# A change to a kernel

A Trainium2 kernel in raw Bass. Each change is traced through the code before it is run; then its result is given, and at the end why.

## The inputs

From the reference program:

~~~python
D_MODEL = 1024
BATCH = 1
SEQ = 256
DEPTH = 2
D_MIX = D_MODEL
HEAD_DIM = 64
A_HEADS = 6
A_DIM = A_HEADS * HEAD_DIM
IDX_HEADS = 4
IDX_DIM = 64
TOPK_MAX = 256
Q_BLOCK = 128
B_HEADS = 6
B_DK = 64
B_DV = 64
B_DIM = B_HEADS * B_DV
HGRN_CHUNK = 64
C_GROUPS = 4
C_DIM = D_MIX - A_DIM - B_DIM
C_GROUP_DIM = C_DIM // C_GROUPS
C_CHUNK = 128
ROPE_THETA = 10000.0
F_DENSE = 2816
N_EXPERTS = 8
TOP_K = 2
F_EXPERT = 3584
N_DENSE = (DEPTH + 1) // 2
N_MOE = DEPTH // 2
EPS = 1e-6
IN_WIDTHS = (A_DIM, HEAD_DIM, HEAD_DIM, IDX_HEADS * IDX_DIM, IDX_DIM, IDX_HEADS, B_HEADS * B_DK, B_HEADS * B_DK, B_HEADS * B_DV, B_HEADS * B_DV, 2 * C_DIM)
IN_DIM = sum(IN_WIDTHS)
N_MEM = 256
SC_WIDTH = D_MODEL // 2
SC_GROUPS = 8
CONV_K = 3
POOL_WIDTH = D_MODEL // 2
POOL_WINDOWS = (2, 4, 8, 16)
POOL_GROUP = POOL_WIDTH // len(POOL_WINDOWS)
EVEN_IN = 3 * SC_WIDTH + POOL_WIDTH
EVEN_MIX = SC_WIDTH + POOL_WIDTH
ML_HEADS = 4
ML_HEAD_DIM = 128
ML_WIDTH = ML_HEADS * ML_HEAD_DIM
def setup_inputs(seed=0):
    out = dict(first_inputs(seed))
    for name, value in second_inputs(seed + 1).items():
        if name != "x":
            out[name + "_2"] = value
    return out
def setup_inputs(seed=0):
    import zlib
    import numpy as np
    out = dict(_drawn_inputs(seed))
    spreads = {}
    factors = {'hgrn_out_norm': 4.284,
     'gmlp_vnorm_g': 5.027,
     'gmlp_vnorm_b': 3.792,
     'gmlp_b_s': 6.053,
     'norm_xattn_g_2': 8.0,
     'mem_norm_g_2': 5.849,
     'od_q_norm_g_2': 8.0,
     'od_kv_norm_g_2': 8.0,
     'od_ml_norm_g_2': 3.313}
    for name, (base, spread) in spreads.items():
        noise = np.random.default_rng([zlib.crc32(name.encode()), seed]).standard_normal(out[name].shape)
        drawn = base * np.exp(spread * noise) if base else spread * noise
        out[name] = __import__('jax').numpy.asarray(drawn.astype(out[name].dtype))
    for name, factor in factors.items():
        out[name] = (out[name] * factor).astype(out[name].dtype)
    return out
~~~

## The kernel

This version passes the check below. Parts that the changes do not touch are left out, as marked.

~~~python
from contextlib import ExitStack
import numpy as np
import concourse.bass as bass
from concourse import mybir
F32 = mybir.dt.float32
R32 = mybir.dt.float32r
I32 = mybir.dt.int32
U8 = mybir.dt.uint8
ALU = mybir.AluOpType
ACT = mybir.ActivationFunctionType
AX = mybir.AxisListType.X
P = 128
S = 256
# ... lines 14 to 26 left out
QKW = NOPE + ROPE_W
# ... lines 28 to 32 left out
RING = 6
# ... lines 34 to 61 left out
def chain(eng, sem):
    done = [0]
    def step(ins):
        done[0] += 1
        ins.then_inc(sem, 1)
        eng.wait_ge(sem, done[0])
    return step
def signal(eng, ins, sem, value):
    ins.then_inc(sem, 1)
    eng.wait_ge(sem, value)
# ... lines 72 to 74 left out
    at, before = 0, {}
    for name, times in events.items():
        before[name] = at
# ... lines 78 to 96 left out
def gemm_jobs(core, view, col, w, k, release, early=None):
# ... lines 98 to 112 left out
def start_job(core, sp, j):
    loads, _ = core.jobs[j]
    for off, k, w, src in loads:
        dst = core.ring[:, j % RING, off:off + k * (w[0] if isinstance(w, tuple) else w)]
        sp.dma_start(dst.rearrange('p (k w) -> p k w', k=k), src).then_inc(core.landed[j % RING], 16)
def wait_job(core, pe, j):
    pe.wait_ge(core.landed[j % RING], LOAD * (j // RING + 1))
def proj(core, name, src, waits, tiles, hi, ready=None, beside=None):
    st = dict(kind='proj', name=name, src=src, waits=waits, ready=ready, tiles=[], hi=hi, s0=core.n_split,
# ... lines 122 to 125 left out
    for view, col, w, k, ksrc, layout, evac, dst in tiles:
# ... lines 127 to 129 left out
        jobs = [(j, k0, kk, core.n_split + i) for i, (j, k0, kk) in enumerate(jobs)]
        core.n_split += len(jobs)
        st['tiles'].append(dict(t=t, jobs=jobs, w=w, k=k, ksrc=ksrc, layout=layout, evac=evac, dst=dst))
# ... lines 133 to 136 left out
def proj_pe(c, pe, st):
# ... lines 138 to 141 left out
    for tl in st['tiles']:
# ... lines 143 to 146 left out
        for j, k0, kk, s in tl['jobs']:
            pe.wait_ge(c.s['proj_lo'], s + 1)
            wh, wl = (chunks(x, kk, w) for x in (st['hi'][(s - st['s0']) % len(st['hi'])], c.ring[:, j % RING, :]))
# ... lines 150 to 172 left out
def proj_out(c, tl, half):
    w = tl['w']
    bank = c.pb[4 + 2 * (tl['t'] % 2) + half]
    if tl['layout'] == 'tok':
        return bank[:, 0:w], tl['dst'](half)
    n = w // (2 * P)
    return bank[:, 0:n * S].rearrange('p (u t) -> p u t', u=n), tl['dst'](half * n, n)
def proj_split_act(c, act, st, j, kk, w, s):
    wait_job(c, act, j)
    H = len(st['hi'])
    if s - H >= st['s0']:
# ... lines 184 to 186 left out
    act.activation(r32(st['hi'][(s - st['s0']) % H][:, 0:n]), c.ring[:, j % RING, 0:n], ACT.Copy)\
       .then_inc(c.s['proj_hi'], 1)
def proj_split_dve(c, dve, st, j, kk, w, s):
# ... lines 190 to 192 left out
    dve.tensor_tensor(r32(words), words, high(st['hi'][(s - st['s0']) % len(st['hi'])][:, 0:n]), ALU.subtract)\
       .then_inc(c.s['proj_lo'], 1)
def first_split(c, eng, st, i):
    if st is None:
        return
    if st['kind'] == 'ffn':
        (ffn_hi if eng is c.act else ffn_lo)(c, eng, st, i, 0, 0)
    else:
        j, k0, kk, s = [x for tl in st['tiles'] for x in tl['jobs']][i]
        w = st['tiles'][0]['w']
        (proj_split_act if eng is c.act else proj_split_dve)(c, eng, st, j, kk, w, s)
def proj_act(c, act, st):
    for sem, v in st['waits']:
        act.wait_ge(c.s[sem], v)
    def evacuate(tl):
        if tl['evac'] == 'copy':
            act.wait_ge(c.s['proj_done'], 2 * tl['t'] + 1)
            src, dst = proj_out(c, tl, 0)
            act.activation(dst, src, ACT.Copy).then_inc(c.s['proj_evac_a'], 1)
    before = None
    for tl in st['tiles']:
        for j, k0, kk, s in tl['jobs']:
            if s >= st['s0'] + st['presplit']:
# ... lines 216 to 220 left out
        before = tl
    evacuate(before)
def proj_dve(c, dve, st):
    def evacuate(tl):
        t, w = tl['t'], tl['w']
        if tl['evac'] == 'copy':
            dve.wait_ge(c.s['proj_done'], 2 * t + 2)
            src, dst = proj_out(c, tl, 1)
            dve.tensor_copy(dst, src).then_inc(c.s['proj_evac_b'], 1)
            return
        for half in range(2):
            dve.wait_ge(c.s['proj_done'], 2 * t + 1 + half)
            src, dst = proj_out(c, tl, half)
            if tl['evac'] == 'add':
                signal(dve, dve.tensor_tensor(dst, src, dst, ALU.add), c.s['proj_evac_' + 'ab'[half]], t + 1)
            else:
                tmp = c.tmp[:, 0:w]
                gate = c.grow[:, 0, tl['evac']:tl['evac'] + w]
                signal(dve, dve.tensor_tensor(tmp, src, gate, ALU.mult), c.s['proj_evac_' + 'ab'[half]], t + 1)
                c.vstep(dve.tensor_tensor(dst, dst, tmp, ALU.add))
    before = None
    for tl in st['tiles']:
        for j, k0, kk, s in tl['jobs']:
            if s >= st['s0'] + st['presplit']:
# ... lines 245 to 251 left out
        before = tl
# ... lines 253 to 259 left out
def norm_act(c, act, st):
# ... lines 261 to 275 left out
    for j in range(4):
        act.wait_ge(c.s['norm_turned'], 4 * k + j + 1)
        for i in range(2):
            kc = 2 * j + i
            scale, shift = st['scale'](kc), st['shift'](kc) if st['shift'] else 0.0
            o = act.activation(r32(c.hT[:, kc, :]), c.pb[j][:, i * S:i * S + S],
                               ACT.Identity if st['shift'] else ACT.Copy, bias=shift, scale=scale)
# ... lines 283 to 294 left out
        dve.tensor_scalar(c.xn[:, n, :], st['src'][:, n, :], c.rstd[:, n:n + 1], None, ALU.mult)\
# ... lines 296 to 382 left out
def ffn_sp(c, sp, st):
# ... lines 384 to 408 left out
    with sp.Fori(1, (steps - 1) // 2) as it:
        for r in (1, 0):
            i = it * 2 + (2 - r)
            for q, back in ((0, 0), (1, 0), (2, 1)):
                sp.wait_ge(c.s['ffn_gu' if q < 2 else 'ffn_down'], i * 2 + (base - 2 - 2 * back))
                par = (r + back) % 2
                ffn_load(c, sp, st, q, i - back, (j0 + 3 * par + q) % RING)
# ... lines 416 to 420 left out
def ffn_ada_sp(c, sp, st, i):
    for a, part, k in ffn_ada_parts(i):
# ... lines 423 to 426 left out
        for h, src in enumerate(ada_source(c, st['ada'], part, k)):
# ... lines 428 to 435 left out
def ffn_loop(eng, st, body):
# ... lines 437 to 443 left out
    with eng.Fori(1, steps // 2) as it:
# ... lines 445 to 449 left out
def split_hi(c, act, st, q, r, m, hi, landed, sem):
    slot = ffn_slot(st, q, r)
    landed(q, r, m)
    act.activation(r32(hi[slot]), c.ring[:, slot, :], ACT.Copy).then_inc(sem, 1)
# ... lines 454 to 523 left out
def ffn_act(c, act, st):
# ... lines 525 to 531 left out
    def copyT(n, m):
        act.wait_ge(c.s[f'ffn_turned{n}'], m + (steps * k + 1))
        act.activation(r32(c.faT[:, n, :, :]), c.pb[6 + n][:, 0:2 * P].rearrange('p (a t) -> p a t', a=2),
                       ACT.Copy).then_inc(c.s[f'ffn_T_hi{n}'], 1)
# ... lines 536 to 599 left out
def ada_job(core, layer, part, k):
    loads = [(i * D, 1, D, a.unsqueeze(1)) for i, a in enumerate(ada_source(core, layer, part, k))]
# ... lines 602 to 604 left out
def ada_add(c, dve, layer, part, k, w):
    n = ada_number(layer, part, k)
    if k == 0:
        if n:
            dve.wait_ge(c.s['ada_folded'], n // KD)
        ins = dve.tensor_scalar(c.ada[:, :], w, c.condT[:, k:k + 1], None, ALU.mult)
    else:
        dve.wait_ge(c.s['ada_sum'], n)
        ins = dve.scalar_tensor_tensor(c.ada[:, :], w, c.condT[:, k:k + 1], c.ada[:, :], ALU.mult, ALU.add)
    ins.then_inc(c.s['ada_sum'], 1)
# ... lines 615 to 622 left out
def ada_fold_rows_pe(c, pe, layer, banks):
    pe.wait_ge(c.s['ada_sum'], ada_number(layer, 2, KD))
    for i, bank in enumerate(banks):
        mm = pe.matmul(bank, c.ones[:, 0:P], c.ada[:, i * 512:i * 512 + 512], start=True, stop=True)
    mm.then_inc(c.s['ada_folded'], 1)
def ada_cols_dve(c, dve, layer, part, src):
# ... lines 629 to 631 left out
    signal(dve, dve.tensor_tensor(c.modC[:, lo:lo + 16], src, c.col2[:, bias:bias + 16], ALU.add),
# ... lines 633 to 636 left out
def ada_rows_dve(c, dve, layer, banks):
    dve.wait_ge(c.s['gate_bias'], 32 * (layer + 1))
    dve.wait_ge(c.s['ada_folded'], 3 * layer + 3)
    for i, bank in enumerate(banks):
        row = c.grow[:, i // 2, (i % 2) * 512:(i % 2) * 512 + 512]
        dve.tensor_tensor(row, row, bank, ALU.add).then_inc(c.s['ada_rows'], 1)
def gate_rows(c, act, layer):
    for g, vec in enumerate(ADA_PARTS[2]):
        act.dma_start(c.grow[:, g, :], c.t['b_ada'][layer:layer + 1, vec * D:vec * D + D]
                      .partition_broadcast(P)).then_inc(c.s['gate_bias'], 16)
def ada_dve(c, dve, st):
    dve.wait_ge(c.s['cond_ready'], 1)
    for i, j in enumerate(st['own']):
# ... lines 650 to 656 left out
def setup_act(c, act):
# ... lines 658 to 661 left out
    for i, name in enumerate(('positions', 'positions_2')):
# ... lines 663 to 670 left out
    def load(dst, src):
        act.dma_start(dst, src).then_inc(c.s['early_loaded'], 16)
# ... lines 673 to 677 left out
def setup_late_act(c, act):
    t = c.t
    def load(dst, src):
        act.dma_start(dst, src).then_inc(c.s['late_loaded'], 16)
# ... lines 682 to 690 left out
def setup_pool(c, pool):
# ... lines 692 to 716 left out
    step(pool.memset(c.AT[:, :, :, :], 0.0))
    pool.memset(c.sink[:, :], 0.0).then_inc(c.s['consts_ready'], 1)
LEVELS = (64, 32, 16, 8, 4, 2, 1)
def setup_angles(c, dve):
# ... lines 721 to 737 left out
    signal(dve, dve.tensor_scalar(c.ang[:, :], c.ang[:, :], 3.1415925, -3.1415925, ALU.min, ALU.max),
           c.s['angles_ready'], 1)
    step(dve.scalar_tensor_tensor(c.angc[:, :], c.ang[:, :], -1.0, c.ang[:, :], ALU.mult, ALU.min))
    signal(dve, dve.tensor_scalar(c.angc[:, :], c.angc[:, :], float(np.pi / 2), None, ALU.add),
           c.s['angles_ready'], 2)
def setup_columns(c, dve):
    for i, (buf, n) in enumerate(((c.col1, NCOL1), (c.col2, NCOL2))):
        dve.wait_ge(c.s['setup_turned'], i + 2)
        c.vstep(dve.tensor_copy(buf[:, 0:n], c.pb[i][:, 0:n]))
def setup_spatial(c, dve):
    for i in range(2):
        dve.wait_ge(c.s['setup_turned'], i + 4)
        c.vstep(dve.tensor_tensor(c.wsT[:, 4 * i:4 * i + 4, :], c.pb[6 + i][:, :].rearrange('p (g t) -> p g t', g=4),
                                  c.triT[:, :].unsqueeze(1).broadcast_to([P, 4, P]), ALU.mult))
def setup_masks(c, dve):
# ... lines 753 to 755 left out
    for i, b in enumerate(LEVELS):
        step(dve.tensor_scalar(c.bits[:, :], c.xor[:, :], int(np.log2(b)), None, ALU.logical_shift_right))
        step(dve.scalar_tensor_tensor(c.lmask[:, i, :], c.bits[:, :], 1.0, c.less[:, :], ALU.is_equal, ALU.mult))
    step(dve.tensor_tensor(c.lmask[:, len(LEVELS), :], c.iotaS[:, :], c.iotaT[:, :], ALU.is_equal))
# ... lines 760 to 764 left out
def setup_pe(c, pe):
# ... lines 766 to 769 left out
    for i, (buf, n) in enumerate(((c.prow1, NCOL1), (c.prow2, NCOL2))):
# ... lines 771 to 790 left out
def attend_pe(c, pe, a):
# ... lines 792 to 794 left out
    for n in range(NT):
        call, s = a['calls'][n], a['keys'](n)
        for bank, rows in enumerate(a['banks']):
            for u, i in enumerate(rows):
# ... lines 799 to 816 left out
        for out, terms in a['pv'](n):
            for x, (v, blk, m) in enumerate(terms):
                mm = pe.matmul(out, v, c.PT[:, blk * P:(blk + m) * P], start=x == 0, stop=x == len(terms) - 1)
        mm.then_inc(c.s['att_out'], 1)
def attend_dve(c, dve, a):
    H = a['heads']
    L = c.L[:, :].rearrange('p (h s) -> p h s', s=S)
    for n in range(NT):
        call, s = a['calls'][n], a['keys'](n)
        if a['mask'] is not None:
# ... lines 827 to 829 left out
        for bank, rows in enumerate(a['banks']):
            m, i = len(rows), rows[0]
            src = c.pb[bank][:, 0:m * S].rearrange('p (h s) -> p h s', s=S)[:, :, 0:s]
            if a['mask'] is None:
                c.vstep(dve.tensor_copy(L[:, i:i + m, 0:s], src))
            else:
                mask = a['mask'](n).unsqueeze(1).broadcast_to([P, m, s])
                c.vstep(dve.tensor_tensor(L[:, i:i + m, 0:s], src, mask, ALU.add))
# ... lines 838 to 844 left out
        dve.tensor_tensor(L[:, 0:H, 0:s], L[:, 0:H, 0:s], c.rsum[:, 0:H].unsqueeze(2).broadcast_to([P, H, s]),
# ... lines 846 to 858 left out
def attend_act(c, act, a):
    H = a['heads']
    for n in range(NT):
# ... lines 862 to 868 left out
        for b in range(0, call['nb'], 2):
            act.wait_ge(c.s['att_turned'], call['t0'] + b + 1)
            w = min(4, nblk - 4 * b) * P
            act.activation(c.PT[:, 4 * b * P:4 * b * P + w], c.pb[4 + b % 3][:, 0:w], ACT.Copy)\
# ... lines 873 to 875 left out
        act.activation(r32(c.hT[:, lo:hi, n * P:n * P + P]), c.pb[7][:, 0:(hi - lo) * P]
                       .rearrange('p (m t) -> p m t', t=P), ACT.Copy).then_inc(c.s['att_mix_hi'], 1)
def rotate(c, dve, x, out, heads, half, cos, sin, s1, s2):
# ... lines 879 to 883 left out
    c.vstep(dve.tensor_tensor(v1, x4, cos.unsqueeze(1).unsqueeze(1).broadcast_to(full), ALU.mult))
    c.vstep(dve.tensor_tensor(v2, x4, sin.unsqueeze(1).unsqueeze(1).broadcast_to(full), ALU.mult))
    c.vstep(dve.tensor_tensor(o4[:, :, 0, :], v1[:, :, 0, :], v2[:, :, 1, :], ALU.subtract))
    c.vstep(dve.tensor_tensor(o4[:, :, 1, :], v1[:, :, 1, :], v2[:, :, 0, :], ALU.add))
def dsa_stage(core, k, evacuated):
    c = core
    order = [0, 2, 4, 1, 3, 5]
    a = dict(heads=A_HEADS, scale=HD ** -0.5, banks=[[0, 1], [2], [3, 4], [5]],
# ... lines 892 to 894 left out
             mask=lambda n: c.sel[:, n, 0:P * (n + 1)],
# ... lines 896 to 910 left out
def dsa_dve(c, dve, st):
# ... lines 912 to 935 left out
    for n in range(NT):
# ... lines 937 to 940 left out
        for h in range(IDX_HEADS):
# ... lines 942 to 944 left out
            else:
                ins = dve.scalar_tensor_tensor(score, r, c.iw[:, n, h:h + 1], score, ALU.mult, ALU.add)
                if h < IDX_HEADS - 1:
                    c.vstep(ins)
        ins.then_inc(c.s['dsa_score'], 1)
# ... lines 950 to 953 left out
        src = score
        for r in range(TOPK // 8):
            c.vstep(dve.max(top, src))
            if r < TOPK // 8 - 1:
                c.vstep(dve.match_replace(work, top, src, TAKEN))
                src = work
        thr = c.top8[:, 7:8]
        sel, eq, pre = c.sel[:, n, 0:s], c.eq[:, 0:s], c.work[:, 0:s]
        c.vstep(dve.tensor_scalar(sel, score, thr, None, ALU.is_gt, ALU.add, accum_out=c.cnt[:, 0:1]))
        c.vstep(dve.tensor_scalar(c.cnt[:, 1:2], c.cnt[:, 0:1], -1.0, float(TOPK), ALU.mult, ALU.add))
        c.vstep(dve.tensor_scalar(eq, score, thr, None, ALU.is_equal))
        c.vstep(dve.tensor_tensor_scan(pre, c.ones[:, 0:s], eq, 0.0, ALU.mult, ALU.add))
        c.vstep(dve.scalar_tensor_tensor(eq, pre, c.cnt[:, 1:2], eq, ALU.is_le, ALU.mult))
        c.vstep(dve.tensor_tensor(sel, sel, eq, ALU.add))
        dve.tensor_scalar(sel, sel, 1.0, -NEG, ALU.subtract, ALU.mult).then_inc(c.s['dsa_sel'], 1)
    attend_dve(c, dve, st['att'])
def dsa_pool(c, pool, st):
    k = st['k']
    for buf, sem_in, sem_out, fill in ((c.score, 'dsa_score', 'dsa_causal', LOWEST), (c.sel, 'dsa_sel', 'dsa_bias', NEG)):
        for n in range(NT):
            pool.wait_ge(c.s[sem_in], 2 * k + n + 1)
            v = buf[:, n, 0:P * (n + 1)]
            pool.affine_select(out=v, in_=v, compare_op=ALU.is_ge, fill=fill, base=n * P,
                               pattern=[[-1, P * (n + 1)]], channel_multiplier=1).then_inc(c.s[sem_out], 1)
def dsa_pe(c, pe, st):
    k = st['k']
    rot = c.xn[:, :, :].rearrange('p n d -> p (n d)')
    for sem, v in st['evacuated']:
        pe.wait_ge(c.s[sem], v)
    if k == 0:
        ada_fold_cols_pe(c, pe, 0, 1, c.pb[4][:, 0:16])
    for n in range(NT):
        pe.wait_ge(c.s['dsa_rot'], 2 * k + n + 1)
        for m in range(7):
            mm = pe.transpose(c.pb[2 * n + m // 4][:, (m % 4) * P:(m % 4) * P + P],
                              rot[:, (n * 7 + m) * P:(n * 7 + m) * P + P], c.ident[:, :])
            if m in (3, 6):
                mm.then_inc(c.s['dsa_turned'], 1)
    pe.wait_ge(c.s['dsa_rT_a'], 2 * k + 2)
    pe.wait_ge(c.s['dsa_rT_b'], 2 * k + 2)
    for n in range(NT):
        s = P * (n + 1)
        for g in range(2):
            for u in range(2):
                mm = pe.matmul(c.pb[2 * n + g][:, u * S:u * S + s], c.rT[HD * g:HD * g + HD, 4 + u, n * P:n * P + P],
                               c.rT[HD * g:HD * g + HD, 6, 0:s], start=True, stop=True)
        mm.then_inc(c.s['dsa_index'], 1)
    pe.wait_ge(c.s['ada_cols'], 2 * k + 2)
    attend_pe(c, pe, st['att'])
def dsa_act(c, act, st):
    k = st['k']
    if k:
        gate_rows(c, act, k)
    for n in range(NT):
        act.wait_ge(c.s['dsa_turned'], 4 * k + 2 * n + 1)
        act.activation(c.rT[:, 0:4, n * P:n * P + P], c.pb[2 * n][:, :].rearrange('p (m t) -> p m t', t=P),
                       ACT.Copy).then_inc(c.s['dsa_rT_a'], 1)
    for n in range(NT):
        s = P * (n + 1)
        act.wait_ge(c.s['dsa_index'], 2 * k + n + 1)
        rel = c.L[:, n * 1024:n * 1024 + 1024].rearrange('p (h s) -> p h s', s=S)
        for g in range(2):
            ins = act.activation(rel[:, 2 * g:2 * g + 2, 0:s],
                                 c.pb[2 * n + g][:, :].rearrange('p (u s) -> p u s', s=S)[:, :, 0:s],
                                 ACT.Relu, scale=HD ** -0.5)
        ins.then_inc(c.s['dsa_rel'], 1)
    attend_act(c, act, st['att'])
HG_LEVELS = ['cross'] + list(LEVELS) + ['diag']
HG_GROUPS = 1 + 2 * (len(LEVELS) + 1)
HG_EXPS = len(LEVELS) + 1
def hg_groups():
    return [(lv, n) for lv in range(len(HG_LEVELS)) for n in ((1,) if lv == 0 else (0, 1))]
def hg_buffers(c):
    w = PAIRS * S
    zT = c.zT[:, :, :].rearrange('p m t -> p (m t)')
    PT = c.PT[:, :]
    b = Core()
    b.q, b.f = zT[:, 0:w], zT[:, w:2 * w]
    b.D = [zT[:, 2 * w:3 * w], zT[:, 3 * w:4 * w]]
    b.k, b.b = zT[:, 4 * w:5 * w], PT[:, 0:w]
    b.QK = [PT[:, w:2 * w], c.L[:, 1024:1024 + w]]
    b.cross = c.L[:, 0:w]
# ... lines 1036 to 1041 stand in the diff
    k = st['k']
    h = hg_buffers(c)
    for sem, v in st['evacuated']:
        dve.wait_ge(c.s[sem], v)
    def to_act(ins, sem='hg_gate'):
        ins.then_inc(c.s[sem], 1)
    to_act(magnitude(dve, h.D[0], h.f))
    if k:
        lb = COL2['hgrn_lb_logits']
        c.vstep(dve.tensor_tensor(c.lbd[:, 0:3], c.col2[:, lb:lb + 3], c.col2[:, lb + 3:lb + 6], ALU.subtract))
        c.vstep(dve.tensor_scalar(c.lbd[:, 3:6], c.lbd[:, 0:3], -1.0, None, ALU.mult))
        to_act(magnitude(dve, c.lbe[:, :], c.lbd[:, :]))
    dve.wait_ge(c.s['hg_log'], 1 if k == 0 else 4)
    c.vstep(dve.scalar_tensor_tensor(h.b, h.f, 0.0, h.D[0], ALU.min, ALU.subtract))
    if k:
        c.vstep(dve.scalar_tensor_tensor(c.lbl[:, :], c.lbd[:, :], 0.0, c.lbe[:, :], ALU.min, ALU.subtract))
    to_act(dve.tensor_tensor(h.k, h.b, h.f, ALU.subtract))
    lf = h.b
    if k:
        for p in range(PAIRS):
            v = slice(p * S, p * S + S)
            c.vstep(dve.tensor_scalar(h.D[1][:, v], h.b[:, v], c.lbd[:, p:p + 1], None, ALU.add))
        to_act(magnitude(dve, h.D[1], h.D[1]))
        for p in range(PAIRS):
            v = slice(p * S, p * S + S)
            c.vstep(dve.tensor_scalar(h.b[:, v], h.b[:, v], c.lbl[:, p:p + 1], c.lbl[:, 3 + p:4 + p], ALU.add, ALU.max))
        dve.wait_ge(c.s['hg_log'], 6)
        c.vstep(dve.tensor_tensor(h.b, h.b, h.D[1], ALU.add))
    c.vstep(dve.tensor_copy(h.D[0], lf))
    for p in range(PAIRS):
        v = slice(p * S, p * S + S)
        c.vstep(dve.tensor_tensor_scan(h.b[:, v], c.resume[:, :], h.D[0][:, v], 0.0, ALU.mult, ALU.add))
    dve.wait_ge(c.s['hg_log'], 2 if k == 0 else 5)
    b4 = h.b.rearrange('p (a c t) -> p a c t', a=PAIRS, c=4)
    n_exp = HG_EXPS * k
    def diff(lv):
        Dn = h.D[lv % 2]
        B = HG_LEVELS[lv]
        if B == 'cross':
            d4 = Dn.rearrange('p (a c t) -> p a c t', a=PAIRS, c=4)
            half = [P, PAIRS, 2, CHUNK]
            last = b4[:, :, :, CHUNK - 1:CHUNK]
            c.vstep(dve.tensor_tensor(d4[:, :, 0:2, :], b4[:, :, 0:2, :], last[:, :, 0:2, :].broadcast_to(half), ALU.subtract))
            one = [P, PAIRS, CHUNK]
            c.vstep(dve.tensor_tensor(d4[:, :, 0, :], d4[:, :, 0, :], last[:, :, 1, :].broadcast_to(one), ALU.subtract))
            c.vstep(dve.tensor_copy(d4[:, :, 2, :], b4[:, :, 2, :]))
            ins = dve.tensor_tensor(d4[:, :, 3, :], b4[:, :, 3, :], last[:, :, 2, :].broadcast_to(one), ALU.add)
        elif B == CHUNK:
            dv, bv = by_block(Dn, B), by_block(h.b, B)
            nb = S * PAIRS // (2 * B)
            c.vstep(dve.tensor_tensor(dv[:, :, 0:B], bv[:, :, 0:B], bv[:, :, B - 1:B].broadcast_to([P, nb, B]), ALU.subtract))
            ins = dve.tensor_copy(dv[:, :, B:2 * B], bv[:, :, B:2 * B])
        else:
            dv, bv = by_block(Dn, B), by_block(h.b, B)
            nb = S * PAIRS // (2 * B)
            ins = dve.tensor_tensor(dv, bv, bv[:, :, B - 1:B].broadcast_to([P, nb, 2 * B]), ALU.subtract)
        ins.then_inc(c.s['hg_diff'], 1)
    def queries_keys(lv):
        B = P if HG_LEVELS[lv] == 'cross' else HG_LEVELS[lv]
        dve.wait_ge(c.s['hg_exp'], n_exp + lv + 1)
        if lv >= 2:
            dve.wait_ge(c.s['hg_pairs'], HG_GROUPS * k + (1 + 2 * (lv - 2)))
        o, e = by_block(h.QK[lv % 2], B), by_block(h.D[lv % 2], B)
        c.vstep(dve.tensor_tensor(o[:, :, 0:B], e[:, :, 0:B], by_block(h.k, B)[:, :, 0:B], ALU.mult))
        dve.tensor_tensor(o[:, :, B:2 * B], e[:, :, B:2 * B], by_block(h.q, B)[:, :, B:2 * B], ALU.mult)\
           .then_inc(c.s['hg_QK'], 1)
    groups = hg_groups()
    def take(lv):
        for g, (glv, n) in enumerate(groups):
            if glv != lv:
                continue
# ... lines 1113 to 1133 stand in the diff
    dve.wait_ge(c.s['hg_square'], 2 * (k + 1))
    dve.tensor_reduce(c.hss[:, :], h.sq.rearrange('p (m v) -> p m v', v=HD), AX, ALU.add).then_inc(c.s['hg_ss'], 1)
    for n in range(NT):
        dve.wait_ge(c.s['hg_silu'], 2 * k + n + 1)
        g = c.z[:, n, Z_BG:Z_BG + 384].rearrange('p (m v) -> p m v', v=HD)
        c.vstep(dve.tensor_tensor(g, g, c.onorm[:, k, :].unsqueeze(1).broadcast_to([P, B_HEADS, HD]), ALU.mult))
    dve.wait_ge(c.s['rstd_ready'], st['rstd'])
    o3 = h.o.rearrange('p (m v) -> p m v', v=HD)
    c.vstep(dve.tensor_tensor(o3, o3, c.hrstd[:, :].unsqueeze(2).broadcast_to([P, NT * B_HEADS, HD]), ALU.mult))
    for n in range(NT):
        dve.tensor_tensor(c.mix[:, n, 384:768], h.o[:, n * 384:n * 384 + 384], c.z[:, n, Z_BG:Z_BG + 384], ALU.mult)\
           .then_inc(c.s['mix_ready'], 1)
def hgrn_act(c, act, st):
    k = st['k']
    h = hg_buffers(c)
    def log_one_plus(buf, n_in, n_out):
        act.wait_ge(c.s['hg_gate'], n_in)
        signal(act, act.activation(buf, buf, ACT.Exp, scale=-1.0), c.s['hg_log_e'], c.n_log_e + 1)
        c.n_log_e += 1
        act.activation(buf, buf, ACT.Ln, bias=1.0).then_inc(c.s['hg_log'], 1)
    g0, l0 = (0, 0) if k == 0 else (2, 2)
    log_one_plus(h.D[0], g0 + 1, l0 + 1)
    if k:
        log_one_plus(c.lbe[:, :], g0 + 2, l0 + 2)
        act.wait_ge(c.s['hg_gate'], g0 + 3)
        for p in range(PAIRS):
            v = slice(p * S, p * S + S)
            ins = act.activation(h.k[:, v], h.k[:, v], ACT.Exp, bias=c.lbl[:, p:p + 1])
        ins.then_inc(c.s['hg_log'], 1)
        log_one_plus(h.D[1], g0 + 4, l0 + 4)
    else:
        act.wait_ge(c.s['hg_gate'], 2)
        act.activation(h.k, h.k, ACT.Exp).then_inc(c.s['hg_log'], 1)
    for lv in range(HG_EXPS):
        B = P if HG_LEVELS[lv] == 'cross' else HG_LEVELS[lv]
        act.wait_ge(c.s['hg_diff'], HG_EXPS * k + lv + 1)
# ... lines 1170 to 1175 stand in the diff
        signal(act, act.activation(o, c.pb[n][:, 0:384], ACT.Copy), c.s['hg_o'], 2 * k + n + 1)
        act.activation(h.sq[:, n * 384:n * 384 + 384], o, ACT.Square).then_inc(c.s['hg_square'], 1)
def hgrn_pool(c, pool, st):
    pool.wait_ge(c.s['hg_ss'], st['k'] + 1)
    c.pstep(pool.tensor_scalar(c.hms[:, :], c.hss[:, :], 1.0 / HD, EPS, ALU.mult, ALU.add))
    pool.tensor_tensor(c.hrstd[:, :], c.hms[:, :], c.neghalf[:, 0:NT * B_HEADS], ALU.pow).then_inc(c.s['rstd_ready'], 1)
def hgrn_pe(c, pe, st):
    k = st['k']
    h = hg_buffers(c)
    for g, (lv, n) in enumerate(hg_groups()):
        if lv < HG_EXPS:
            pe.wait_ge(c.s['hg_QK'], HG_EXPS * k + lv + 1)
            keys = queries = h.QK[lv % 2]
# ... lines 1189 to 1195 stand in the diff
        for par in range(2):
            half = slice(HD * par, HD * par + HD)
            for p in range(PAIRS):
                mm = pe.matmul(c.pb[2 * (g % 4) + par][:, p * P:p * P + P],
# ... lines 1200 to 1206 stand in the diff
            out = c.pb[n][:, hd * HD:hd * HD + HD]
            v = slice(Z_BI + hd * HD, Z_BI + hd * HD + HD)
            mm = pe.matmul(out, c.AT[:, n, i, :], c.z[:, n, v], start=True, stop=n == 0)
            if n:
                mm = pe.matmul(out, h.cross[:, i * P:i * P + P], c.z[:, 0, v], start=False, stop=True)
        mm.then_inc(c.s['hg_out'], 1)
def gmlp_act(c, act, st):
    k = st['k']
    for n in range(NT):
        uv = c.z[:, n, Z_UV:Z_UV + 512]
        act.activation(uv, uv, ACT.Gelu).then_inc(c.s['gm_gelu'], 1)
    for n in range(NT):
        act.wait_ge(c.s['gm_centred'], 2 * k + n + 1)
        act.activation(c.L[:, 0:256], c.z[:, n, Z_UV + 256:Z_UV + 512], ACT.Square,
                       accum_out=c.gss[:, n:n + 1]).then_inc(c.s['gm_ss'], 1)
        act.wait_ge(c.s['gm_ss'], 2 * k + n + 1)
    for n in range(NT):
        g = c.z[:, n, Z_BG:Z_BG + 384]
        act.activation(g, g, ACT.Silu).then_inc(c.s['hg_silu'], 1)
def gmlp_pool(c, pool, st):
    k = st['k']
    pool.wait_ge(c.s['gm_ss'], 2 * (k + 1))
    c.pstep(pool.tensor_scalar(c.gms[:, :], c.gss[:, :], 1.0 / 256, EPS, ALU.mult, ALU.add))
    pool.tensor_tensor(c.grstd[:, :], c.gms[:, :], c.neghalf[:, 0:NT], ALU.pow).then_inc(c.s['rstd_ready'], 1)
def gmlp_dve(c, dve, st):
    k = st['k']
    for sem, v in st['evacuated']:
        dve.wait_ge(c.s[sem], v)
    for n in range(NT):
        v = c.z[:, n, Z_UV + 256:Z_UV + 512]
        dve.wait_ge(c.s['gm_gelu'], 2 * k + n + 1)
        c.vstep(dve.tensor_reduce(c.gsum[:, n:n + 1], v, AX, ALU.add))
        c.vstep(dve.tensor_scalar(c.gsum[:, n:n + 1], c.gsum[:, n:n + 1], 1.0 / 256, None, ALU.mult))
        signal(dve, dve.tensor_scalar(v, v, c.gsum[:, n:n + 1], None, ALU.subtract), c.s['gm_centred'], 2 * k + n + 1)
    dve.wait_ge(c.s['rstd_ready'], st['rstd'])
    for n in range(NT):
        v = c.z[:, n, Z_UV + 256:Z_UV + 512]
        c.vstep(dve.scalar_tensor_tensor(v, v, c.grstd[:, n:n + 1], c.vng[:, k, :], ALU.mult, ALU.mult))
        dve.tensor_tensor(v, v, c.vnb[:, k, :], ALU.add).then_inc(c.s['gm_v'], 1)
    for n in range(NT):
        dve.wait_ge(c.s['gm_mixed'], 2 * k + n + 1)
        for g in range(4):
            bs = COL2['gmlp_b_s'] + 4 * k + g
            u = c.z[:, n, Z_UV + 64 * g:Z_UV + 64 * g + 64]
            ins = dve.scalar_tensor_tensor(c.mix[:, n, 768 + 64 * g:832 + 64 * g], c.pb[2 + n][:, 64 * g:64 * g + 64],
                                           c.col2[:, bs:bs + 1], u, ALU.add, ALU.mult)
        ins.then_inc(c.s['mix_ready'], 1)
def gmlp_pe(c, pe, st):
    k = st['k']
    pe.wait_ge(c.s['att_mixT'], 2 * (k + 1))
    for n in range(NT):
        pe.wait_ge(c.s['gm_v'], 2 * k + n + 1)
        for g in range(4):
            at = Z_UV + 256 + 64 * g
            mm = pe.matmul(c.pb[2 + n][:, 64 * g:64 * g + 64], c.wsT[:, 4 * k + g, :], c.z[:, n, at:at + 64],
                           start=True, stop=True)
        mm.then_inc(c.s['gm_mixed'], 1)
    ada_fold_rows_pe(c, pe, k, [bank[:, :] for bank in c.pb[4:8]])
def turn_stage(core, k, chunks, ready):
    st = dict(kind='turn', k=k, ready=ready, banks=[chunks[i:i + 2] for i in range(0, len(chunks), 2)],
              b0=core.turn['b'])
    core.turn['b'] += len(st['banks'])
    return st
def turn_pe(c, pe, st):
    for sem, v in st['ready']:
        pe.wait_ge(c.s[sem], v)
    for b, chunks in enumerate(st['banks']):
        for i, ch in enumerate(chunks):
            for n in range(NT):
                mm = pe.transpose(c.pb[b][:, i * S + n * P:i * S + n * P + P], c.mix[:, n, ch * P:ch * P + P], c.ident[:, :])
        mm.then_inc(c.s['turned'], 1)
def turn_act(c, act, st):
    for b, chunks in enumerate(st['banks']):
        m = len(chunks)
        act.wait_ge(c.s['turned'], st['b0'] + b + 1)
        act.activation(r32(c.hT[:, chunks[0]:chunks[0] + m, :]), c.pb[b][:, 0:m * S].rearrange('p (m t) -> p m t', t=S),
                       ACT.Copy).then_inc(c.s['turn_hi'], 1)
def turn_dve(c, dve, st):
    for b, chunks in enumerate(st['banks']):
        m = len(chunks)
# ... lines 1287 to 1293 left out
def even_dve(c, dve, st):
# ... lines 1295 to 1309 left out
    for g, w in enumerate(POOL_WINDOWS):
# ... lines 1311 to 1333 left out
def xa_stage(core, ready):
    c = core
    a = dict(heads=XA_HEADS, scale=XA_D ** -0.5, banks=[[0, 1], [2, 3]], keys=lambda n: S,
             q=lambda i, n: c.zT[:, i, n * P:n * P + P], k=lambda i, n: c.zT[:, 8 + i, :], mask=None,
# ... lines 1338 to 1353 left out
def mlstm_dve(c, dve, st):
# ... lines 1355 to 1373 left out
    signal(dve, dve.tensor_copy(c.gcols[:, :], c.pb[1][:, 0:4 * H]), c.s['ml_vector'], ML_VECTOR['cols'] + 1)
    w = c.PT[:, 0:3 * H * P].rearrange('p (x h t) -> p x h t', x=3, h=H)
    for x, (m, n) in enumerate(ML_TILES):
        for h in range(H):
            row = c.pb[2 + h // 2][:, (h % 2) * S + n * P:(h % 2) * S + n * P + P]
            a = c.gcols[:, m * H + h:m * H + h + 1]
            if m == n:
                ins = dve.scalar_tensor_tensor(w[:, x, h, :], row, a, c.maskK[:, :], ALU.add, ALU.min)
            else:
                ins = dve.tensor_scalar(w[:, x, h, :], row, a, 0.0, ALU.add, ALU.min)
        ins.then_inc(c.s['ml_vector'], 1)
# ... lines 1385 to 1395 left out
    for n in range(NT):
        bank = c.pb[0 if n == 0 else 7]
        out = c.mix[:, n, 0:512].rearrange('p (h v) -> p h v', h=H)
        c.vstep(dve.tensor_tensor(out, bank[:, :].rearrange('p (h v) -> p h v', h=H),
                                  c.mden[:, n * H:n * H + H].unsqueeze(2).broadcast_to([P, H, P]), ALU.mult))
# ... lines 1401 to 1409 left out
    for n in range(NT):
        out = c.mix[:, n, 0:512].rearrange('p (h v) -> p h v', h=H)
        c.vstep(dve.tensor_tensor(out, out, c.mrstd[:, n * H:n * H + H].unsqueeze(2).broadcast_to([P, H, P]), ALU.mult))
# ... lines 1413 to 1416 left out
def mlstm_act(c, act, st):
    r = c.grows
    act.wait_ge(c.s['ml_vector'], ML_VECTOR['abs'] + 1)
    signal(act, act.activation(r[:, 2, :], r[:, 2, :], ACT.Exp, scale=-1.0), c.s['ml_scalar'], ML_SCALAR['log'] + 1)
# ... lines 1421 to 1434 left out
def mlstm_pe(c, pe, st):
# ... lines 1436 to 1442 left out
    for x, (m, n) in enumerate(ML_TILES):
# ... lines 1444 to 1448 left out
    for i, row in enumerate((4, 6)):
# ... lines 1450 to 1457 left out
    for n in range(NT):
        pe.wait_ge(c.s['ml_vector'], ML_VECTOR['sw'] + (1 if n == 0 else 3))
        bank = c.pb[0 if n == 0 else 7]
        for h in range(H):
            xs = [x for x, (_, nn) in enumerate(ML_TILES) if nn == n]
            for i, x in enumerate(xs):
# ... lines 1464 to 1467 left out
            for i, x in enumerate(xs):
# ... lines 1469 to 1473 left out
def mla_in_act(c, act, st):
    for i, (at, m) in enumerate(LATENTS):
# ... lines 1476 to 1479 left out
def mla_in_pool(c, pool, st):
    pool.wait_ge(c.s['la_ss'], 4)
    for i, (_, m) in enumerate(LATENTS):
# ... lines 1483 to 1485 left out
def mla_in_dve(c, dve, st):
    dve.wait_ge(c.s['rstd_ready'], st['rstd'])
    for i, (at, m) in enumerate(LATENTS):
# ... lines 1489 to 1508 left out
def mla_stage(core, ready):
    c = core
    a = dict(heads=MLA_HEADS, scale=QKW ** -0.5, banks=[[0, 1], [2, 3], [4, 5], [6, 7]],
             keys=lambda n: P * (n + 1),
             q=lambda i, n: c.zT[0:QKW, i, n * P:n * P + P], k=lambda i, n: c.zT[0:QKW, 8 + i, 0:P * (n + 1)],
             mask=lambda n: c.maskQ2[:, P - n * P:2 * P], mask_ready=lambda n: [],
# ... lines 1515 to 1519 left out
def mla_dve(c, dve, st):
# ... lines 1521 to 1523 left out
    for n in range(NT):
# ... lines 1525 to 1527 left out
        kr = c.z[:, n, OD_KR:OD_KR + ROPE_W].unsqueeze(1)
        rotate(c, dve, kr, kr, 1, ROPE_W // 2, cos, sin, c.PT[:, 0:32], c.PT[:, 256:288])
        c.vstep(dve.tensor_copy(kcat[:, n, :, NOPE:QKW], kr.broadcast_to([P, MLA_HEADS, ROPE_W])))
# ... lines 1531 to 1534 left out
def mla_evacuate(c, eng, par):
    for b in range(par, 8, 2):
        n, what, h0 = b // 4, (b // 2) % 2, 4 * (b % 2)
        eng.wait_ge(c.s['la_T'], b + 1)
        src = c.pb[b][0:QKW, :].rearrange('p (h t) -> p h t', h=4)
        dst = c.zT[0:QKW, 8 * what + h0:8 * what + h0 + 4, n * P:n * P + P]
        ins = eng.tensor_copy(dst, src) if par else eng.activation(dst, src, ACT.Copy)
        ins.then_inc(c.s['la_T_' + 'ab'[par]], 1)
# ... lines 1543 to 1578 left out
def moe_load(c, sp, q, e, i, m, slot, sem):
    w = c.ring[:, slot, :]
    if q < 2:
        w = w.rearrange('p (k s n) -> p k s n', k=4, s=2)
        for s, view in enumerate((c.moe_gate, c.moe_up)):
# ... lines 1584 to 1619 left out
def overflow(c, eng, run):
    eng.wait_ge(c.s['me_count'], 1)
    most = eng.value_load(c.count[0:1, 0:1], min_val=0, max_val=S)
    with eng.If(most > P):
# ... lines 1624 to 1636 left out
def moe_experts(eng, expert):
    with eng.Fori(0, (N_EXP - 2) // 2) as pair:
# ... lines 1639 to 1642 left out
def moe_body_loop(eng, body, extra, next_extra, end):
    def expert(e, m0, half, known):
        last = known == N_EXP - 1
        with eng.Fori(1, GATHER_STEP // 2) as it:
# ... lines 1647 to 1658 left out
    moe_experts(eng, expert)
# ... lines 1660 to 1749 left out
def moe_pe(c, pe, st):
# ... lines 1751 to 1753 left out
    for n in range(NT):
        for i, h in enumerate((c.hL, c.hT)):
# ... lines 1756 to 1769 left out
    for i, buf in enumerate((c.slots, c.gates)):
# ... lines 1771 to 1792 left out
def moe_pass_act(c, act, st, p):
    E = moe_sems(c, p)
    def take_gather(e, half, g, src):
        act.wait_ge(E['gathered'], e * 4 + (g + 1 + moe_before(p, 'gathered')))
        for i in range(2):
            kc = 2 * g + i
            ins = act.activation(r32(c.hTe[half][:, kc, :]), src[:, i * P:i * P + P], ACT.Identity,
                                 bias=c.modC[:, 16 + kc:17 + kc], scale=c.modA[:, 8 + kc:9 + kc])
        ins.then_inc(E['hTa'], 1)
# ... lines 1802 to 1809 left out
    def body(r, m, ahead, extra):
# ... lines 1811 to 1817 left out
        act.activation(r32(c.faT[:, 0, :, :]), c.pb[7][:, 0:2 * P].rearrange('p (a t) -> p a t', a=2), ACT.Copy)\
# ... lines 1819 to 1822 left out
    def take_sum(e, known=None):
        act.wait_ge(E['down'], (e + 1) * MOE_STEPS + moe_before(p, 'down'))
        for h in range(2):
            ins = act.activation(c.ye[:, h * 512:h * 512 + 512], c.pb[4 + h][:, :], ACT.Copy)
        ins.then_inc(E['ye'], 1)
# ... lines 1828 to 1838 left out
def moe_pass_dve(c, dve, st, p):
    E = moe_sems(c, p)
    def one_hot(e1):
        for n in range(NT):
            ins = dve.tensor_tensor(c.onehot[:, n, :], c.slotF2[:, p * P:p * P + P],
                                    c.slots[:, n, bass.ds(e1 - 1, 1)].broadcast_to([P, P]), ALU.is_equal)
        ins.then_inc(E['onehot'], 1)
    def take_gather(e, half, g, src):
        dve.wait_ge(E['hTa'], e * 4 + (g + 1 + moe_before(p, 'hTa')))
        hTe, hLe = c.hTe[half], c.hLe[half]
        for i in range(2):
            kc = 2 * g + i
            ins = dve.tensor_scalar(hLe[:, kc, :], src[:, i * P:i * P + P], c.modA[:, 8 + kc:9 + kc],
                                    c.modC[:, 16 + kc:17 + kc], ALU.mult, ALU.add)
        signal(dve, ins, E['hLe_sum'], e * 4 + (g + 1 + moe_before(p, 'hLe_sum')))
# ... lines 1854 to 1887 left out
def moe_dve(c, dve, st):
# ... lines 1889 to 1902 left out
    signal(dve, dve.tensor_scalar(c.mexp[:, :], c.mexp[:, :], 0.0, None, ALU.min), c.s['mo_vector'], MO_VECTOR['logit_less'] + 1)
# ... lines 1904 to 1916 left out
    signal(dve, dve.tensor_scalar(c.slots[:, :, :], c.slots[:, :, :], 1.0, None, ALU.subtract), c.s['mo_vector'], MO_VECTOR['slots'] + 1)
    dve.wait_ge(c.s['mo_tensor'], MO_TENSOR['rows'] + 1)
    dve.tensor_copy(c.mrows[:, :, :], c.pb[2][0:N_EXP, :].rearrange('p (a t) -> p a t', a=2)).then_inc(c.s['mo_vector'], 1)
    for b in range(8):
        dve.wait_ge(c.s['mo_tensor'], MO_TENSOR['spread'] + b + 1)
        dst = (c.slotsB, c.gatesB)[b // 4][:, 2 * (b % 4):2 * (b % 4) + 2, :]
        signal(dve, dve.tensor_copy(dst, c.pb[4 + b % 4][:, :].rearrange('p (e t) -> p e t', e=2)),
# ... lines 1924 to 1937 left out
def make_plan(c):
# ... lines 1939 to 1951 left out
    def norm(src, scale, shift=None, waits=None, mod=0):
# ... lines 1953 to 1958 left out
    def tok(view, lo, hi, dst, k=KD, ksrc=0, evac='copy'):
        return [(view, a, min(512, hi - a), k, ksrc, 'tok', evac,
                 (lambda n, a=a: dst(n, a - lo, min(512, hi - a)))) for a in range(lo, hi, 512)]
# ... lines 1962 to 2002 left out
    for l in range(2):
# ... lines 2004 to 2008 left out
        else:
            v = rows_view(t['od_w_in_2'][0])
            dst = lambda n, off, w: c.z[:, n, off:off + w]
            p = add(proj(c, 'od_in', c.hsplit, [], feat(v, 0, 1024, 0) + tok(v, 1024, 2728, dst), c.hi_in, h))
# ... lines 2013 to 2024 left out
        dst = lambda n, off, w: c.z[:, n, off:off + w]
        add(proj(c, 'xa_kv', c.hsplit, [], feat(v, 0, 512, 8) + tok(v, 512, 1024, dst), c.hi_in, h))
# ... lines 2027 to 2036 left out
    for i, st in enumerate(st for st in stages if st['kind'] in POOL and st['kind'] != 'dsa'):
        st['rstd'] = i + 1
    last_tile = None
    for st, after in zip(stages, stages[1:]):
# ... lines 2041 to 2047 left out
def build(nc, tensors, out, stop=None):
    c = Core()
    c.t = tensors
    with ExitStack() as ctx:
# ... lines 2052 to 2062 left out
        c.pb = [ctx.enter_context(nc.psum_tensor(f'bank{i}', [P, 512], F32)) for i in range(8)]
# ... lines 2064 to 2077 left out
        c.AT = shared('AT', [P, NT, B_HEADS, P])
# ... lines 2079 to 2093 left out
        c.lmask = sb('lmask', [P, len(LEVELS) + 1, P], U8)
# ... lines 2095 to 2129 left out
        c.hLe = [a[:, 0:KD * P].rearrange('p (k t) -> p k t', k=KD)
                 for a in (c.AT[:, :, :, :].rearrange('p n h t -> p (n h t)'), c.ada)]
# ... lines 2132 to 2220 left out
DVE = dict(ada=ada_dve, norm=norm_dve, proj=proj_dve, dsa=dsa_dve, gmlp=gmlp_dve, hgrn=hgrn_dve, turn=turn_dve,
           ffn=ffn_dve, moe=moe_dve, even=even_dve, xa=xa_dve, mlstm=mlstm_dve, mla_in=mla_in_dve, mla=mla_dve,
           final=final_dve)
# ... lines 2224 to 2238 left out
~~~

## The check

Each version is built for the chip and then run in the instruction-level simulator with its race detector on. The run must end, and the outputs must be finite and agree with the reference within bounds. A version can fail by a data race, a semaphore race, a deadlock, NaN or inf, wrong values, a read of memory that it has not written, or a refusal by the build. The simulator fills memory that was never written with NaN and refuses most reads of bytes that still belong to an earlier tile. The race detector takes semaphore waits and drains, with what follows from them, as order. Queue order serves between TensorE's matmuls and transposes, except in the row-tile case below; on another engine it does not order a compute instruction's write after an earlier compute instruction's read, whatever the distance. It also counts as data races, when nothing orders them, two engines on one PSUM bank and 32-partition quadrant, reads included; two matmuls from different row tiles of one tiling mode into one bank and quadrant; and two Pool instructions in which different Q7 cores both read or both write the same 16 partitions, the cores being counted from each operand's start partition. A wait on an engine's compute instruction covers its earlier compute instructions. Most reads of SBUF or PSUM bytes last written under another tensor's name are refused, padding included.

## Change 1, to the kernel above

~~~diff
--- before.py
+++ after.py
@@ -1036,6 +1036,29 @@
     b.o = c.xn[:, 0, 0:w]
     b.sq = c.xn[:, 1, 0:w]
     return b
+HG_PLAIN = 5
+def hgrn_taken(c, eng, k, g):
+    if g < HG_PLAIN:
+        eng.wait_ge(c.s['hg_copied'], HG_PLAIN * k + g + 1)
+    else:
+        eng.wait_ge(c.s['hg_taken'], (HG_GROUPS - HG_PLAIN) * k + (g - HG_PLAIN) + 1)
+def hgrn_copy_act(c, act, k, lv):
+    h = hg_buffers(c)
+    for g, (glv, n) in enumerate(hg_groups()):
+        if glv != lv:
+            continue
+        act.wait_ge(c.s['hg_pairs'], HG_GROUPS * k + g + 1)
+        for par in range(2):
+            src = c.pb[2 * (g % 4) + par][:, 0:3 * P].rearrange('p (m t) -> p m t', t=P)
+            if lv == 0:
+                dst = h.cross[:, par * 3 * P:(par + 1) * 3 * P].rearrange('p (m t) -> p m t', t=P)
+                ins = act.activation(dst, src, ACT.Copy)
+            else:
+                B = HG_LEVELS[lv]
+                for s0 in range(0, P, 2 * B):
+                    ins = act.activation(c.AT[s0:s0 + B, n, 3 * par:3 * par + 3, s0 + B:s0 + 2 * B],
+                                         src[s0:s0 + B, :, s0 + B:s0 + 2 * B], ACT.Copy)
+        ins.then_inc(c.s['hg_copied'], 1)
 def by_block(ap, B):
     return ap.rearrange('p (b t) -> p b t', t=2 * B)
 def hgrn_dve(c, dve, st):
@@ -1113,21 +1136,19 @@
             dve.wait_ge(c.s['hg_pairs'], HG_GROUPS * k + g + 1)
             for par in range(2):
                 src = c.pb[2 * (g % 4) + par][:, 0:3 * P].rearrange('p (m t) -> p m t', t=P)
-                if lv == 0:
-                    dst = h.cross[:, par * 3 * P:(par + 1) * 3 * P].rearrange('p (m t) -> p m t', t=P)
-                    ins = dve.tensor_copy(dst, src)
-                else:
-                    mask = c.lmask[:, lv - 1, :].unsqueeze(1).broadcast_to([P, 3, P])
-                    ins = dve.copy_predicated(c.AT[:, n, 3 * par:3 * par + 3, :], mask, src)
-            signal(dve, ins, c.s['hg_taken'], HG_GROUPS * k + g + 1)
+                mask = c.lmask[:, lv - 1, :].unsqueeze(1).broadcast_to([P, 3, P])
+                ins = dve.copy_predicated(c.AT[:, n, 3 * par:3 * par + 3, :], mask, src)
+            signal(dve, ins, c.s['hg_taken'], (HG_GROUPS - HG_PLAIN) * k + (g - HG_PLAIN) + 1)
     diff(0)
     for lv in range(HG_EXPS):
         queries_keys(lv)
+        if lv == 4:
+            hgrn_taken(c, dve, k, HG_PLAIN - 1)
         if lv == 0:
             ada_rows_dve(c, dve, k, [bank[:, :] for bank in c.pb[4:8]])
         if lv + 1 < HG_EXPS:
             diff(lv + 1)
-        if lv:
+        if lv > 3:
             take(lv - 1)
     take(HG_EXPS - 1)
     take(HG_EXPS)
@@ -1170,6 +1191,8 @@
         v = by_block(h.D[lv % 2], B)
         act.activation(v[:, :, 0:B], v[:, :, 0:B], ACT.Exp, scale=-1.0)
         act.activation(v[:, :, B:2 * B], v[:, :, B:2 * B], ACT.Exp).then_inc(c.s['hg_exp'], 1)
+        if 2 <= lv < 5:
+            hgrn_copy_act(c, act, k, lv - 2)
     for n in range(NT):
         act.wait_ge(c.s['hg_out'], 2 * k + n + 1)
         o = h.o[:, n * 384:n * 384 + 384]
@@ -1189,7 +1212,7 @@
         else:
             keys, queries = h.k, h.q
         if g >= 4:
-            pe.wait_ge(c.s['hg_taken'], HG_GROUPS * k + g - 3)
+            hgrn_taken(c, pe, k, g - 4)
         elif g == 2:
             pe.wait_ge(c.s['ada_rows'], 4 * (k + 1))
         m = 0 if lv == 0 else n
@@ -1200,7 +1223,7 @@
                                keys[half, p * S + m * P:p * S + m * P + P],
                                queries[half, p * S + n * P:p * S + n * P + P], start=True, stop=True)
         mm.then_inc(c.s['hg_pairs'], 1)
-    pe.wait_ge(c.s['hg_taken'], HG_GROUPS * (k + 1))
+    hgrn_taken(c, pe, k, HG_GROUPS - 1)
     for n in range(NT):
         for hd in range(B_HEADS):
             i = 3 * (hd % 2) + hd // 2
~~~

### Trace

1. The diff, hunk by hunk.
 - New `HG_PLAIN = 5`; `hgrn_taken` picks semaphore `hg_copied` (g < 5) or `hg_taken` (g ≥ 5); `hgrn_copy_act` lets ScalarE move PSUM banks `2 * (g % 4) + par` into `h.cross` (L[:, 0:768]) or rectangles of `c.AT`.
 - `take` loses its `lv == 0` branch and renumbers `hg_taken` by 12 per layer.
 - The DVE loop waits for copies at `lv == 4`; `take(lv - 1)` starts at lv 4.
 - `hgrn_act` calls the copy for levels 0, 1, 2 at lv 2, 3, 4.
 - `hgrn_pe` uses `hgrn_taken` for bank reuse and before the output matmuls.

2. Counts. LEVELS has 7 entries, so HG_LEVELS has 9, HG_EXPS = 8, HG_GROUPS = 17. `hg_groups` gives g0 = (0,1), g1,g2 = level 1 (B=64), g3,g4 = level 2 (B=32), g5,g6 = level 3, up to g15,g16 = level 8. Levels 0 to 2 are exactly five groups, so `HG_PLAIN` fits. The DVE takes level 3 at lv 4 up to level 6 at lv 7, then `take(HG_EXPS - 1)` and `take(HG_EXPS)`: six levels, 12 groups, matching `HG_GROUPS - HG_PLAIN`. The first signal for k=0 is 1 at g5 and the last is 12 at g16; k=1 runs 13 to 24. ScalarE raises `hg_copied` 1 to 5, then 6 to 10. Every wait formula agrees.

3. Does the rectangle equal the mask? `lmask` holds `(xor >> log2 b) == 1` times `less`, partition s against column t. The construction of `less` is left out, but the masks must select key s before query t for the causal sum, and `queries_keys` puts keys in the lower half of each 2B block and queries in the upper. B=64 then selects s in 0..63, t in 64..127; the copy has s0 = 0, `c.AT[0:64, n, .., 64:128]`. B=32 selects [0:32, 32:64] and [64:96, 96:128]; the copy runs s0 = 0 and 64. Same elements, same values; nothing outside is touched, so earlier zeros remain.

4. Operand legality. ScalarE reads PSUM and writes SBUF, per the Trainium skill's PSUM page. Start partitions are 0 and 64, with 64 or 32 rows, equal on input and output. Shapes are [64,3,64] and [32,3,32] on both sides; the cross copy is [128,3,128] on both. Matmuls write 3·128 columns of each bank, so each read column was written.

5. Can the engines wait in a circle? ScalarE at lv 2 needs `hg_diff` 3, and diff(2) is issued in DVE trip lv 1, which needs only `hg_exp` 2. ScalarE signals exp 3, then waits `hg_pairs` 1 for g0; TensorE needs `hg_QK` 1 for that. At lv 3 it waits pairs 2 and 3; g2 needs `ada_rows`, issued in DVE trip 0. At lv 4 exp 5 comes first, then pairs 4 and 5; g4 needs copied 1, already done at lv 2, and `hg_QK` 3. DVE trip 4 waits exp 5, pairs 5, then copied 5. Trip 5 waits pairs 7: g5 needs copied 2, g6 copied 3. Trip 6 waits pairs 9: g7 and g8 need copied 4 and 5. g9 needs `hg_taken` 1, from take(3) in trip 4. g16 needs taken of g12 (level 6), issued in trip 7. Then pairs 16, 17 feed take(8). No cycle appears.

6. Are AT writes from two engines ordered? `copy_predicated` spans whole rows of AT, overlapping the rectangles. The first one is in take(3), after `hgrn_taken(c, dve, k, HG_PLAIN - 1)`, that is `hg_copied` ≥ 5k + 5, so all ScalarE copies precede it. In the other direction, k=1 copies follow k=0 DVE writes and TensorE reads: TensorE waited taken 12 before its output matmuls, and ScalarE waited `hg_out`. That closes both sides.

7. Who ordered the Pool memset of AT before ScalarE's first write? `step(pool.memset(c.AT...))` is followed by the increment on `consts_ready`. ScalarE's copy waits `hg_pairs`, which follows TensorE and DVE work. Where each engine waits on `consts_ready` is left out; TensorE's transposes with `c.ident` need only the setup of `c.ident`, so the chain has to start from a wait for this last increment, likely DVE's, and runs on through `hg_QK` and `hg_pairs`.

8. Is the cross write into L safe against earlier users? The gelu stage's ScalarE `Square` writes L[:, 0:256], and ScalarE then waits `gm_ss` itself. Earlier DVE uses of L are covered because `hg_pairs` follows `hg_QK`, and that follows earlier DVE work. Earlier TensorE reads precede the signalled matmul. QK[1] begins at column 1024, outside 0:768.

9. Banks. g4 writes banks 0,1 after copied 1; g5 writes 2,3 after copied 2; g8 writes 0,1 after copied 5; g9 writes 2,3 after taken 1. Within a group only the last activation increments, but a wait on it covers the earlier ones on that engine. The output matmuls into banks 0 and 1 come after taken g16, which lies behind DVE's copied wait; this also covers reads of `h.cross` and of the rectangles. ScalarE and DVE never share a bank without TensorE having been signalled by the first.

10. The removed takes also removed DVE self-waits in trips 1 to 3. Does some write now trail an unfinished read? diff(2) overwrites D[0], read last by the unwaited second product of trip 0. In trip 1 the first product of `queries_keys(1)` goes through `c.vstep`, whose wait covers every earlier DVE instruction. diff(3) over D[1] is likewise covered by the vstep in `queries_keys(2)`. QK[0] rewritten in trip 2 waits `hg_pairs` 1; QK[1] in trip 3 waits pairs 3, that is g1 and g2. `queries_keys(lv)` sees ScalarE's in-place exponentials through `hg_exp`. The old order did not lean on the removed waits.

11. Semaphores. `hg_copied` is raised only by ScalarE and `hg_taken` only by DVE, both monotone, with no clear in the printed code. How `c.s` creates its names is left out and not guessed at.

12. Weighing. The riskiest new access is ScalarE's unmasked write into AT beside DVE's full-width predicated writes; the wait on `hg_copied` in trip 4 closes it. Values, banks, counts and progress agree, so the forecast is that the version completes correctly.

Verdict before the run: it passes the check (chance of passing: 88 in 100).

### Result

The version passed the check. It also gave the right result on a Trainium2 chip.

## Why change 1 passed

A near version failed with a data race:

~~~text
RaceCondition: Single-core race (core 0)
WRITE(AT) without proper synchronization with prior op WRITE(AT) which is Activation instruction #111, but this WRITE is only synchronized with Activation instructions through #110.
Prior Instruction I-10801 : ACT Activation wait:S[hg_pairs]>=4 out=[dt.float32@AT_set+32:[[1536, 32], [128, 3], [1, 32]]] in=[dt.float32@bank6_set+32:[[512, 32], [128, 3], [1, 32]], 0, 1, 0] func=ActivationFunctionType.Copy 
Current Instruction I-13627 : DVE CopyPredicated wait:S[hg_pairs]>=6 out=[dt.float32@AT_set:[[1536, 128], [1, 384]]] in=[dt.uint8@lmask_set+256:[[1024, 128], [0, 3], [1, 128]], dt.float32@bank2_set:[[512, 128], [1, 384]]] 
~~~

From that version to this one:

~~~diff
--- before.py
+++ after.py
@@ -1143,4 +1143,6 @@
     for lv in range(HG_EXPS):
         queries_keys(lv)
+        if lv == 4:
+            hgrn_taken(c, dve, k, HG_PLAIN - 1)
         if lv == 0:
             ada_rows_dve(c, dve, k, [bank[:, :] for bank in c.pb[4:8]])
~~~

The riskiest place is `c.AT`, now written by two engines in this stage. ScalarE's rectangles lie inside the full `[P, 3, P]` view that `copy_predicated` writes.

In the near version the first `take(3)` waited only on pairs. Its ordering behind ScalarE came from `hg_exp` 5, which ScalarE raises just before `hgrn_copy_act(c, act, k, lv - 2)` at lv 4, and from `hg_pairs` 6, whose g5 needs only `hg_copied` 2. Neither covers the level 2 copies.

The message fits. I-10801 waits `hg_pairs` 4, so it is g3: bank 6, 32 rows, columns from 32. I-13627 waits `hg_pairs` 6, so it is g5: bank 2, `lmask` offset 256, level 3, the same n = 0. DVE was synchronized through Activation #110 and the copy is #111; #110 is likely the `hg_exp` 5 instruction.

`hgrn_taken(c, dve, k, HG_PLAIN - 1)` waits for `hg_copied` 5k + 5, and `hg_copied` is raised by ScalarE's last copy of each group, so all five are done. It cannot block: g3 and g4 need only `hg_QK` 3 and, for g4, `hg_copied` 1. The rule is the message's: overlapping writes by two engines need a wait. In the kernel before the change, DVE alone wrote these AT elements in `take`.

The trace in hindsight. The forecast was right. Step 6 decided it: it names the `hg_copied` wait as what puts every ScalarE copy before the first `copy_predicated`, the pair that the near version's message reports. Recounted and in agreement: 5 and 12 groups, the `hg_taken` range 13 to 24, the rectangles for 64 and 32, and the bank reuse of g4, g5, g8 and g9. Step 3 rested on the left-out construction of `less`, step 7 on left-out `consts_ready` waits and step 11 on how `c.s` is made; the pass settles those for the simulator, and the chip's right result agrees.

To carry over. When part of a buffer's writes moves to another engine, check that the first overlapping write left behind is ordered behind the moved writes, as by a wait on their own semaphore; a count that the new writer raises before those copies does not cover them.
